# A change to a kernel

A Trainium2 kernel in Tile for eight cores. Each change is traced through the code before it is run; then its result is given, and at the end why.

## The reference

~~~python
import math
import jax, jax.numpy as jnp
from jax import lax
import numpy as np
D_MODEL = 1024
BATCH = 1
SEQ = 512
DEPTH = 2
N_MIXERS = 2
N_CONV = (DEPTH + 1) // 2
N_ATTN = DEPTH // 2
CONV_WIDTH = 31
N_HEADS = 8
HEAD_DIM = D_MODEL // (2 * N_HEADS)
V_DIM = 2 * HEAD_DIM
Q_BLOCK = 128
NUM_BUCKETS = 32
MAX_EXACT = NUM_BUCKETS // 2
MAX_DISTANCE = 128
D_FF = int(math.ceil(8 * D_MODEL / 3 / 256) * 256)
PLE_DIM = 256
EPS = 1e-6
kernel_name = "hybrid_conformer_diffattn_trunk"
def rms_norm(x, g):
    xf = x.astype(jnp.float32)
    y = xf * lax.rsqrt(jnp.mean(xf * xf, axis=-1, keepdims=True) + EPS)
    return (y * g.astype(jnp.float32)).astype(x.dtype)
def layer_norm(x, g, b):
    xf = x.astype(jnp.float32)
    mu = jnp.mean(xf, axis=-1, keepdims=True)
    xc = xf - mu
    var = jnp.mean(xc * xc, axis=-1, keepdims=True)
    y = xc * lax.rsqrt(var + EPS) * g.astype(jnp.float32) + b.astype(jnp.float32)
    return y.astype(x.dtype)
def conformer_conv(x, w_pw1, b_pw1, dw_w, dw_b, ln_g, ln_b, w_pw2, b_pw2):
    a = x @ w_pw1 + b_pw1
    u = a[..., :D_MODEL] * jax.nn.sigmoid(a[..., D_MODEL:])
    u = lax.conv_general_dilated(
        u, dw_w[:, None, :].astype(u.dtype), window_strides=(1,),
        padding=[(CONV_WIDTH - 1, 0)],
        dimension_numbers=("NWC", "WIO", "NWC"),
        feature_group_count=D_MODEL) + dw_b
    u = jax.nn.silu(layer_norm(u, ln_g, ln_b))
    return u @ w_pw2 + b_pw2
def t5_bucket(dist):
    n = jnp.maximum(dist, 0)
    is_small = n < MAX_EXACT
    nf = jnp.maximum(n, 1).astype(jnp.float32)
    large = MAX_EXACT + (jnp.log(nf / MAX_EXACT) / math.log(MAX_DISTANCE / MAX_EXACT)
                         * (NUM_BUCKETS - MAX_EXACT)).astype(jnp.int32)
    large = jnp.minimum(large, NUM_BUCKETS - 1)
    return jnp.where(is_small, n, large)
def diff_attention(x, w_qkv, q_g, k_g, lq1, lk1, lq2, lk2, sub_g, w_o, rel_bias, lambda_init):
    B, S, _ = x.shape
    qkv = x @ w_qkv
    q, k, v = jnp.split(qkv, 3, axis=-1)
    q = rms_norm(q.reshape(B, S, N_HEADS, 2, HEAD_DIM), q_g) * (HEAD_DIM ** -0.5)
    k = rms_norm(k.reshape(B, S, N_HEADS, 2, HEAD_DIM), k_g)
    v = v.reshape(B, S, N_HEADS, V_DIM)
    q = jnp.transpose(q, (0, 2, 3, 1, 4))
    k = jnp.transpose(k, (0, 2, 3, 1, 4))
    v = jnp.transpose(v, (0, 2, 1, 3))
    lam = (jnp.exp(jnp.sum(lq1.astype(jnp.float32) * lk1.astype(jnp.float32)))
           - jnp.exp(jnp.sum(lq2.astype(jnp.float32) * lk2.astype(jnp.float32)))
           + lambda_init)
    n_blk = S // Q_BLOCK
    qb = jnp.moveaxis(q.reshape(B, N_HEADS, 2, n_blk, Q_BLOCK, HEAD_DIM), 3, 0)
    k_pos = jnp.arange(S, dtype=jnp.int32)
    def block(args):
        q_blk, bi = args
        q_pos = bi * Q_BLOCK + jnp.arange(Q_BLOCK, dtype=jnp.int32)
        dist = q_pos[:, None] - k_pos[None, :]
        bias = jnp.transpose(rel_bias[t5_bucket(dist)], (2, 0, 1)).astype(jnp.float32)
        logits = jnp.einsum('bhcqd,bhckd->bhcqk', q_blk, k).astype(jnp.float32)
        logits = logits + bias[None, :, None]
        logits = jnp.where(dist >= 0, logits, -jnp.inf)
        probs = jax.nn.softmax(logits, axis=-1)
        w = probs[:, :, 0] - lam * probs[:, :, 1]
        return jnp.einsum('bhqk,bhkd->bhqd', w.astype(v.dtype), v)
    outs = lax.map(block, (qb, jnp.arange(n_blk, dtype=jnp.int32)))
    o = jnp.transpose(outs, (1, 0, 3, 2, 4)).reshape(B, S, N_HEADS, V_DIM)
    o = rms_norm(o, sub_g) * (1.0 - lambda_init)
    return o.reshape(B, S, N_HEADS * V_DIM) @ w_o
def swiglu(x, w_gate, w_up, w_down):
    return (jax.nn.silu(x @ w_gate) * (x @ w_up)) @ w_down
def setup_float32(seed: int = 0) -> dict:
    key = jax.random.key(0)
    ks = iter(jax.random.split(key, 64))
    f32 = jnp.float32
    def nrm(shape, scale):
        return jax.random.normal(next(ks), shape, f32) * scale
    def gain(shape):
        return 1.0 + nrm(shape, 0.05)
    D = D_MODEL
    return {
        "x": nrm((BATCH, SEQ, D), 1.0),
        "p": nrm((DEPTH, BATCH, SEQ, PLE_DIM), 1.0),
        "conv_norm_g": gain((N_CONV, D)),
        "conv_w_pw1": nrm((N_CONV, D, 2 * D), D ** -0.5),
        "conv_b_pw1": nrm((N_CONV, 2 * D), 0.02),
        "conv_dw_w": nrm((N_CONV, CONV_WIDTH, D), CONV_WIDTH ** -0.5),
        "conv_dw_b": nrm((N_CONV, D), 0.02),
        "conv_ln_g": gain((N_CONV, D)),
        "conv_ln_b": nrm((N_CONV, D), 0.02),
        "conv_w_pw2": nrm((N_CONV, D, D), D ** -0.5),
        "conv_b_pw2": nrm((N_CONV, D), 0.02),
        "attn_norm_g": gain((N_ATTN, D)),
        "attn_w_qkv": nrm((N_ATTN, D, 3 * D), D ** -0.5),
        "attn_q_norm_g": gain((N_ATTN, HEAD_DIM)),
        "attn_k_norm_g": gain((N_ATTN, HEAD_DIM)),
        "attn_lambda_q1": nrm((N_ATTN, HEAD_DIM), 0.1),
        "attn_lambda_k1": nrm((N_ATTN, HEAD_DIM), 0.1),
        "attn_lambda_q2": nrm((N_ATTN, HEAD_DIM), 0.1),
        "attn_lambda_k2": nrm((N_ATTN, HEAD_DIM), 0.1),
        "attn_sub_norm_g": gain((N_ATTN, V_DIM)),
        "attn_w_o": nrm((N_ATTN, D, D), D ** -0.5),
        "rel_bias": nrm((NUM_BUCKETS, N_HEADS), 0.5),
        "ffn_norm_g": gain((DEPTH, D)),
        "ffn_w_gate": nrm((DEPTH, D, D_FF), D ** -0.5),
        "ffn_w_up": nrm((DEPTH, D, D_FF), D ** -0.5),
        "ffn_w_down": nrm((DEPTH, D_FF, D), D_FF ** -0.5),
        "ple_norm_g": gain((DEPTH, D)),
        "ple_w_gate": nrm((DEPTH, D, D), D ** -0.5),
        "ple_w_proj": nrm((DEPTH, PLE_DIM, D), PLE_DIM ** -0.5),
    }
def reference_float32(x, p, conv_norm_g, conv_w_pw1, conv_b_pw1, conv_dw_w, conv_dw_b, conv_ln_g,
              conv_ln_b, conv_w_pw2, conv_b_pw2, attn_norm_g, attn_w_qkv, attn_q_norm_g,
              attn_k_norm_g, attn_lambda_q1, attn_lambda_k1, attn_lambda_q2, attn_lambda_k2,
              attn_sub_norm_g, attn_w_o, rel_bias, ffn_norm_g, ffn_w_gate, ffn_w_up, ffn_w_down,
              ple_norm_g, ple_w_gate, ple_w_proj):
    h = x
    for i in range(DEPTH):
        j = i // N_MIXERS
        if i % N_MIXERS == 0:
            u = rms_norm(h, conv_norm_g[j])
            h = h + conformer_conv(u, conv_w_pw1[j], conv_b_pw1[j], conv_dw_w[j], conv_dw_b[j],
                                   conv_ln_g[j], conv_ln_b[j], conv_w_pw2[j], conv_b_pw2[j])
        else:
            lambda_init = 0.8 - 0.6 * math.exp(-0.3 * i)
            u = rms_norm(h, attn_norm_g[j])
            h = h + diff_attention(u, attn_w_qkv[j], attn_q_norm_g[j], attn_k_norm_g[j],
                                   attn_lambda_q1[j], attn_lambda_k1[j], attn_lambda_q2[j],
                                   attn_lambda_k2[j], attn_sub_norm_g[j], attn_w_o[j],
                                   rel_bias, lambda_init)
        u = rms_norm(h, ffn_norm_g[i])
        h = h + swiglu(u, ffn_w_gate[i], ffn_w_up[i], ffn_w_down[i])
        gate = jax.nn.sigmoid(rms_norm(h, ple_norm_g[i]) @ ple_w_gate[i])
        h = h + gate * (p[i] @ ple_w_proj[i])
    return h
_drawn_inputs = setup_float32
def setup_float32(seed=0):
    import zlib
    import numpy as np
    out = dict(_drawn_inputs(seed))
    spreads = {}
    factors = {'conv_b_pw1': 3.077,
     'conv_ln_b': 3.371,
     'attn_q_norm_g': 3.123,
     'attn_k_norm_g': 3.233,
     'attn_lambda_k1': 2.939,
     'attn_lambda_k2': 4.573,
     'attn_sub_norm_g': 2.749,
     'ple_norm_g': 5.69}
    for name, (base, spread) in spreads.items():
        noise = np.random.default_rng([zlib.crc32(name.encode()), seed]).standard_normal(out[name].shape)
        drawn = base * np.exp(spread * noise) if base else spread * noise
        out[name] = __import__('jax').numpy.asarray(drawn.astype(out[name].dtype))
    for name, factor in factors.items():
        out[name] = (out[name] * factor).astype(out[name].dtype)
    return out
def setup_inputs():
    return {k: jnp.asarray(v).astype(jnp.bfloat16) for k, v in setup_float32(0).items()}
def reference(**inputs):
    out = reference_float32(**{k: v.astype(jnp.float32) for k, v in inputs.items()})
    return jax.tree.map(lambda v: v.astype(jnp.bfloat16), out)
~~~

## The kernel

This version passes the check below. Parts that the changes do not touch are left out, as marked.

~~~python
import contextlib
import math
import numpy as np
import concourse.bass as bass
from concourse import mybir
from concourse.masks import make_identity
AF = mybir.ActivationFunctionType
ALU = mybir.AluOpType
AX = mybir.AxisListType
BF = mybir.dt.bfloat16
F32 = mybir.dt.float32
H = mybir.dt.float16
I32 = mybir.dt.int32
MAGIC = 1597463007.0
RC = (1.876339316563275, -1.251581544281001, 0.37524306284942643)
G = [list(range(8))]
A8 = ("core_a", "core_b", "hbm")
EPS = 1e-6
LINIT = 0.8 - 0.6 * math.exp(-0.3 * 1)
NEG = -1.0e30
def input_shard_spec():
    return {
        "p": (None, None, A8, None),
        "conv_dw_w": (None, None, A8),
        "conv_dw_b": (None, A8),
        "rel_bias": (None, A8),
        "ffn_w_gate": (None, None, A8),
        "ffn_w_up": (None, None, A8),
        "ffn_w_down": (None, A8, None),
    }
def _onehot():
    n = np.arange(0, 512)
    nf = np.maximum(n, 1).astype(np.float32)
    large = 16 + (np.log(nf / np.float32(16)) / np.float32(math.log(8.0)) * np.float32(16)).astype(np.int32)
    large = np.minimum(large, 31)
    bucket = np.where(n < 16, n, large)
    oh = np.zeros((33, 640), np.float32)
    for i in range(640):
        d = 511 - i
        oh[bucket[d] if d >= 0 else 32, i] = 1.0
    import ml_dtypes
    return oh.astype(ml_dtypes.bfloat16)
def _bc(ap, n):
    return bass.AP(tensor=ap.tensor, offset=ap.offset, ap=[list(a) for a in ap.ap] + [[0, n]])
def _bcmid(ap, n):
    a = [list(x) for x in ap.ap]
    return bass.AP(tensor=ap.tensor, offset=ap.offset, ap=[a[0], [0, n]] + a[1:])
def kernel(tc, ins, outs):
    nc = tc.nc
    E = mybir.EngineType
    V, S, P, T = nc.vector, nc.scalar, nc.gpsimd, nc.tensor
    out = outs[0]
    with contextlib.ExitStack() as es:
        wp = es.enter_context(tc.sbuf_pool(name="w", bufs=1))
        ap_ = es.enter_context(tc.sbuf_pool(name="act", bufs=1))
        tp = es.enter_context(tc.sbuf_pool(name="tmp", bufs=2))
        pp = es.enter_context(tc.psum_pool(name="ps", bufs=8))
        dp = es.enter_context(tc.tile_pool(name="dr", bufs=1, space=bass.MemoryType.DRAM))
        def bank(shape=(128, 512), dt=F32):
            return pp.tile(list(shape), dt, name="bank", tag="bank")
        def dep_on(inst, dep, cls=mybir.DependencyClass.Sync):
            if dep is not None:
                tc.add_manual_dep(
                    inst.ins, dep.ins.name, mybir.DependencyInfo(cls, mybir.DependencyReason.DATA), reason="order"
                )
        def load(dst, src, dep=None):
            i = nc.sync.dma_start(out=dst, in_=src if isinstance(src, bass.AP) else src[:])
            dep_on(i, dep)
            return i
        SETS = {"exp": "natural_log_exp_and_others", "silu": "silu_and_others"}
        NOSYNC = mybir.DependencyClass.NoSync
        act_state = {"pre": S.preload_act_table_set(SETS["silu"]), "users": []}
        def act_set(name):
            pre = S.preload_act_table_set(SETS[name])
            for u in act_state["users"]:
                dep_on(pre, u, NOSYNC)
            act_state.update(pre=pre, users=[])
        def act(dst, src, func, **kw):
            i = S.activation(dst, src, func, **kw)
            if func in (AF.Ln, AF.Exp, AF.Silu, AF.Tanh):
                dep_on(i, act_state["pre"], NOSYNC)
                act_state["users"].append(i)
            return i
        pid = nc.sync.partition_id()
        early = wp.tile([128, 8, 1024], BF, name="early", tag="wpg")
        xt = [early[:, i, :] for i in range(4)]
        rA = wp.tile([128, 128], BF, name="rowsA")
        rB = wp.tile([128, 128], BF, name="rowsB")
        rC = wp.tile([8, 128], BF, name="rowsC")
        V.memset(rA[:], 0.0)
        rows = {"dw": 0, "db": 31, "lg": 32, "lb": 40, "b2": 48}
        def v8(a):
            return a.rearrange("(k c) -> k c", c=128)
        def xload(i):
            load(xt[i], ins["x"][0][i * 128 : (i + 1) * 128, :])
# ... lines 96 to 98 left out
        pw1 = wp.tile([128, 8, 2, 128], BF, name="pw1", tag="wpp")
        w1v = ins["conv_w_pw1"][0].rearrange("(k p) (t c) -> p k t c", p=128, t=2)
        brep = wp.tile([1, 2, 128], BF, name="brep")
# ... lines 102 to 110 left out
        xs = wp.tile([64, 1024], BF, name="xs")
        load(xs[:], ins["x"][0][bass.ds(pid * 64, 64), :])
        ident = wp.tile([128, 128], BF, name="ident")
        make_identity(nc, ident[:])
        identh = wp.tile([128, 128], H, name="identh")
        anti = wp.tile([128, 128], BF, name="anti")
        P.memset(anti[:], 0.0)
        P.affine_select(
            out=anti[:], in_=anti[:], compare_op=ALU.not_equal, fill=1.0, base=-127, pattern=[[1, 128]], channel_multiplier=1
        )
        id32 = wp.tile([128, 32], H, name="id32")
        def late_consts():
            for q in range(4):
                act(id32[q * 32 : q * 32 + 32, :], ident[q * 32 : q * 32 + 32, q * 32 : q * 32 + 32], AF.Copy)
            act(identh[:], ident[:], AF.Copy)
        warm = wp.tile([128, 512], BF, name="warm")
        V.memset(warm[:], 0.0)
        def spin(n, w=512):
            b = bank()
            for _ in range(n):
                T.matmul(b[:, 0:w], warm[:, 0:128], warm[:, 0:w], start=True, stop=True)
        bones = wp.tile([128, 128], BF, name="bones")
        P.memset(bones[:], 0.0)
        P.memset(bones[0:64, 0:64], 1.0)
        P.memset(bones[64:128, 64:128], 1.0)
        epst = wp.tile([128, 1], F32, name="epst")
        P.memset(epst[:], EPS)
        onesb = wp.tile([1, 128], BF, name="onesb")
        V.memset(onesb[:], 1.0)
        ones = wp.tile([128, 128], BF, name="ones")
        V.memset(ones[:], 1.0)
        onesh = wp.tile([128, 128], H, name="onesh")
        V.memset(onesh[:], 1.0)
        def rsqrt(dst, src, n, scale, bias=None):
            l = tp.tile([128, n], F32, name=f"ln{n}")
            act(l[:], src, AF.Ln, scale=scale, bias=epst[:] if bias is None else bias)
            return act(dst, l[:], AF.Exp, scale=-0.5)
        def vrsqrt(dst, v, n):
            y = tp.tile([128, n], F32, name=f"rsy{n}")
            V.tensor_scalar(y[:].bitcast(I32), v.bitcast(I32), -0.5, MAGIC, ALU.mult, ALU.add)
            t = tp.tile([128, n], F32, name=f"rst{n}")
            c = tp.tile([128, n], F32, name=f"rsc{n}")
            V.tensor_tensor(t[:], y[:], v, ALU.mult)
            V.tensor_tensor(t[:], t[:], y[:], ALU.mult)
            V.scalar_tensor_tensor(c[:], t[:], RC[1] / RC[2], t[:], ALU.add, ALU.mult)
            V.tensor_scalar(c[:], c[:], RC[2], RC[0], ALU.mult, ALU.add)
            V.tensor_tensor(dst, y[:], c[:], ALU.mult)
        vec = wp.tile([128, 128], F32, name="vecA")
        vech = wp.tile([128, 128], H, name="vecAh")
        vcg = wp.tile([128, 8], F32, name="vcg")
        def cv(nm, n=8):
            return vec[:, rows[nm] : rows[nm] + n]
        def cvh(nm, n=8):
            return vech[:, rows[nm] : rows[nm] + n]
        upad = [ap_.tile([128, 288], H, name=f"upad{i}") for i in range(2)]
        V.memset(upad[0][:, 0:30], 0.0)
        brepf = ap_.tile([128, 2, 128], BF, name="brepf")
        wdg = ap_.tile([128, 31, 32], H, name="wdg")
        xTs = [ap_.tile([128, 8, 128], H, name=f"xT{i}", tag=["rcv0", "rcv2", "rcv4", "ev0True"][i]) for i in range(4)]
        sx = ap_.tile([128, 4], F32, name="sx")
        rx = ap_.tile([128, 4], F32, name="rx")
        def xstat(i):
            j = tp.tile([128, 1024], BF, name="sqx", tag="vq")
            act(j[:], xt[i], AF.Square, accum_out=sx[:, i : i + 1])
        def xprep(i):
            b = bank((128, 8, 128), BF)
            for k in range(8):
                T.transpose(b[:, k, :], xt[i][:, k * 128 : (k + 1) * 128], ident[:])
            for f in range(2):
                sl = slice(4 * f, 4 * f + 4)
                V.tensor_tensor(xTs[i][:, sl, :], b[:, sl, :], _bc(vcg[:, sl], 128), ALU.mult)
        def glu_mm(q):
            ps = bank((128, 256))
            for k in range(8):
                T.matmul(
                    ps[:],
                    xTs[q][:, k, :],
                    pw1[:, k, :, :].rearrange("p t c -> p (t c)"),
                    start=(k == 0),
                    stop=(k == 7),
                )
            return ps
        def glu(q, ps):
            ag = tp.tile([128, 2, 128], F32, name="ag", tag="rq")
# ... lines 195 to 202 left out
            t = tp.tile([128, 128], H, name="sgx")
            act(t[:], ag[:, 1, :], AF.Tanh, scale=0.5)
            u = tp.tile([128, 128], H, name="u")
            V.scalar_tensor_tensor(u[:], t[:], 1.0, ag[:, 0, :], ALU.add, ALU.mult)
            return u
        def glu_tr(q, u):
            b = bank((128, 128), H)
            T.transpose(b[:], u[:], identh[:])
            o = 30 + 128 * (q % 2)
            V.tensor_copy(upad[q // 2][:, o : o + 128], b[:])
            if q == 1:
                act(upad[1][:, 0:30], b[:, 98:128], AF.Copy)
        def conv(hv):
            ps = pcs[hv] = [bank() for _ in range(4)]
            for t in range(8):
                for i in range(4):
                    for j in range(4):
# ... lines 220 to 229 left out
                        )
        def conv_out(hv):
            for i in range(4):
                if i % 2:
                    act(parts[hv][i // 2][:, i % 2, :], pcs[hv][i][:, 0:256], AF.Copy)
                else:
                    V.tensor_copy(parts[hv][i // 2][:, i % 2, :], pcs[hv][i][:, 0:256])
        def conv_sum(hv):
            pc = bank((128, 256))
            for i in range(4):
                T.matmul(pc[i * 32 : i * 32 + 32, :], id32[:], parts[hv][i // 2][:, i % 2, :], start=True, stop=True, skip_group_check=True)
            h = 256 * hv
            V.tensor_scalar(cs[:, h : h + 128], pc[:, 0:128], 0.5, cv("db", 1), ALU.mult, ALU.add)
            act(cs[:, h + 128 : h + 256], pc[:, 128:256], AF.Identity, scale=0.5, bias=cv("db", 1))
        cs = ap_.tile([128, 512], H, name="cs")
        h0 = ap_.tile([128, 8, 64], F32, name="h0")
        parts = [
            [ap_.tile([128, 2, 256], H, name=f"part{hv}{i}", tag=["snd0", "snd2", "snd4", "hid"][2 * hv + i]) for i in range(2)]
# ... lines 248 to 259 left out
        vx = ap_.tile([128, 4], F32, name="vx")
# ... lines 261 to 297 left out
        def wload(name, src, k, n, dep, chunk=2):
            tag = {"wo": "pw2", "pw2": "pw2"}.get(name, name.rstrip("01"))
            t = wp.tile([128, k, n], BF, name=name, tag=tag)
            sv = src[0 : k * 128, :].rearrange("(k p) n -> p k n", p=128)
            for a in range(0, k, chunk):
                load(t[:, a : a + chunk, :], sv[:, a : a + chunk, :], dep)
            return t
        pw2 = wload("pw2", ins["conv_w_pw2"][0], 8, 1024, None)
        cr = ap_.tile([128, 8, 64], H, name="cr")
        def a2a(dst, src):
            with tc.collective(replica_groups=G, shared_outs=[dst], sems=1) as cc:
                inc = cc.remote_dma_broadcast_einops(dst, src, remote_sem=cc.sems[0], rearrange="R p S f -> S p R f")
                cc.wait_inc(cc.sems[0], inc, acquire=[dst])
        a2a(cr[:], cs[:].rearrange("p (s f) -> p s f", s=8))
        def sum_bcast(ps, src, w=None):
            for k in range(8):
                i = T.matmul(ps, (w or ones)[:], src[:, k, :], start=(k == 0), stop=(k == 7))
            return i
        def ffn_weights(l, dep, dep2, dep0=None):
            wg = wload(f"wg{l}", ins["ffn_w_gate"][l], 8, 352, dep0, 8)
            wu = wload(f"wu{l}", ins["ffn_w_up"][l], 8, 352, dep, 8)
            wd = wp.tile([128, 3, 1024], BF, name=f"wd{l}", tag="wd")
            load(wd[:, 0:2, :], ins["ffn_w_down"][l][0:256, :].rearrange("(k p) n -> p k n", p=128), dep2)
            load(wd[0:96, 2, :], ins["ffn_w_down"][l][256:352, :], dep2)
            return wg, wu, wd
        pm1 = bank((128, 64))
        first = sum_bcast(pm1[:], cr, onesh)
        sqc = tp.tile([128, 8, 64], BF, name="sq")
        act(sqc[:, 0:4, :], cr[:, 0:4, :], AF.Square)
        V.tensor_tensor(sqc[:, 4:8, :], cr[:, 4:8, :], cr[:, 4:8, :], ALU.mult)
        pm2 = bank((128, 64))
        sum_bcast(pm2[:], sqc)
        ffw = [ffn_weights(0, first, first), None]
        P.memset(rB[:], 0.0)
        load(rB[0:8, :], v8(ins["attn_norm_g"][0]))
# ... lines 333 to 337 left out
        load(rB[42:43, :], ins["attn_sub_norm_g"])
        for i, nm in enumerate(["q1", "k1", "q2", "k2"]):
            load(rB[64 + i : 65 + i, 0:64], ins[f"attn_lambda_{nm}"])
        mu = ap_.tile([128, 64], H, name="mu")
        V.tensor_scalar(mu[:], pm1[:], 1.0 / 1024, None, ALU.mult)
        m2 = ap_.tile([128, 64], F32, name="m2")
        V.scalar_tensor_tensor(m2[:], pm1[:], 1.0 / 1024, mu[:], ALU.mult, ALU.mult)
        vv = ap_.tile([128, 64], F32, name="vv")
        V.scalar_tensor_tensor(vv[:], pm2[:], 1.0 / 1024, m2[:], ALU.mult, ALU.subtract)
        V.tensor_scalar(vv[:], vv[:], 0.0, EPS, ALU.max, ALU.add)
        rl = ap_.tile([128, 64], H, name="rl")
        xg = ap_.tile([128, 8, 64], H, name="xg")
        V.tensor_tensor(xg[:], cr[:], _bcmid(mu[:], 8), ALU.subtract)
        vrsqrt(rl[:], vv[:], 64)
        ys = ap_.tile([128, 8, 64], H, name="ys")
        yn = [tp.tile([128, 4, 64], H, name=f"y{hf}") for hf in range(2)]
        for hf in (1, 0):
            V.tensor_tensor(yn[hf][:], xg[:, 4 * hf : 4 * hf + 4, :], _bcmid(rl[:], 4), ALU.mult)
        for k in range(4, 8):
            act(ys[:, k, :], yn[1][:, k - 4, :], AF.Silu, scale=cv("lg")[:, k : k + 1], bias=cv("lb")[:, k : k + 1])
        for k in range(4):
            V.tensor_scalar(yn[0][:, k, :], yn[0][:, k, :], cv("lg")[:, k : k + 1], cv("lb")[:, k : k + 1], ALU.mult, ALU.add)
        act(ys[:, 0:4, :], yn[0][:], AF.Silu)
        vecB = wp.tile([128, 128], F32, name="vecB")
        pv = bank((128, 128), BF)
        T.transpose(pv[:], rB[:], ident[:])
        V.tensor_copy(vecB[:], pv[:])
        def gB(o, n=8):
            return vecB[:, o : o + n]
        NP = 4
        def proj_resid(w, a, hres, nm):
            h = ap_.tile([128, 8, 64], F32, name=nm)
            for j in range(NP):
                ps = bank((128, 2, 64))
                for d in range(2):
                    for k in range(8):
                        dd = 2 * j + d
                        T.matmul(ps[:, d, :], w[:, k, dd * 128 : (dd + 1) * 128], a[:, k, :], start=(k == 0), stop=(k == 7))
                sl = slice(2 * j, 2 * j + 2)
                V.tensor_tensor(h[:, sl, :], ps[:], hres[:, sl, :], ALU.add)
            return h
        def norm_send(h, g, nm, want_v=False):
            hg = [ap_.tile([128, 2, 64], H, name=f"{nm}hg{j}", tag=f"hg{j}") for j in range(NP)]
            ev = [ap_.tile([128, 8, 2, 64], H, name=f"{nm}ev{j}", tag=f"ev{j}{nm != 'at'}") for j in range(NP)]
            sq = tp.tile([128, 8, 64], BF, name="sq")
            for j in range(NP):
                sl = slice(2 * j, 2 * j + 2)
                V.tensor_tensor(hg[j][:], h[:, sl, :], _bc(g[:, sl], 64), ALU.mult)
                act(sq[:, sl, :], h[:, sl, :], AF.Square)
            pm = bank((128, 64))
            sum_bcast(pm[:], sq)
            nst = 2 if want_v else 1
            st = ap_.tile([128, nst, 64], H, name=nm + "st")
            v = tp.tile([128, 64], F32, name="vst")
            V.tensor_scalar(v[:], pm[:], 1.0 / 1024, EPS, ALU.mult, ALU.add)
            if want_v:
                V.tensor_scalar(st[:, 1, :].bitcast(BF), v[:], 64.0 * EPS, None, ALU.mult)
            vrsqrt(st[:, 0, :], v[:], 64)
            est = ap_.tile([128, 8, nst, 64], H, name=nm + "est")
            with tc.collective(replica_groups=G, shared_outs=[e[:] for e in ev] + [est[:]], sems=NP + 1) as cc:
                incs = []
                for j in range(NP):
                    incs.append(
                        cc.remote_dma_broadcast_einops(ev[j][:], hg[j][:], remote_sem=cc.sems[j], repeat="R p d t -> S p R d t")
                    )
                incs.append(
                    cc.remote_dma_broadcast_einops(est[:], st[:], remote_sem=cc.sems[NP], repeat="R p d t -> S p R d t")
                )
                for j in range(NP):
                    cc.wait_inc(cc.sems[j], incs[j], acquire=[ev[j][:]])
                cc.wait_inc(cc.sems[NP], incs[NP], acquire=[est[:]])
            return ev, est
        def rhs(ev, k):
            return ev[k // 2][:, :, k % 2, :]
        def tok(t):
            return t.rearrange("p (r t) -> p r t", r=8)
        def ple_weights(l, dep):
            pt = wp.tile([64, 256], BF, name=f"p{l}")
            load(pt[:], ins["p"][l][0], dep)
            wpp = wload(f"wpp{l}", ins["ple_w_proj"][l], 2, 1024, dep)
            wpg = wload(f"wpg{l}", ins["ple_w_gate"][l], 8, 1024, dep)
            return wpg, wpp, pt
        def ple_proj(l, w):
# ... lines 421 to 424 left out
            pT = ap_.tile([128, 2, 64], BF, name=f"pT{l}")
            V.tensor_copy(pT[:], b[:])
            ps = bank((128, 8, 64))
            for d in range(8):
                for k in range(2):
                    T.matmul(ps[:, d, :], wpp[:, k, d * 128 : (d + 1) * 128], pT[:, k, :], start=(k == 0), stop=(k == 1))
            pr = ap_.tile([128, 8, 64], H, name=f"pr{l}")
            V.tensor_scalar(pr[:], ps[:], 0.5, None, ALU.mult)
            return pr
        PIECES = [(0, 2), (2, 4), (4, 6), (6, 7), (7, 8)]
        def ffn_ple(l, h, ev, est, hook, odt):
            wg, wu, wd = ffw[l]
            rb = est[:, :, 0, :]
            hid = ap_.tile([128, 3, 512], H, name=f"hid{l}", tag="hid")
            M = [128, 128, 96]
            for m in range(3):
# ... lines 441 to 449 left out
                gn = tp.tile([128, 512], H, name="gn")
                V.tensor_tensor(tok(gn[0:mm, :]), tok(a[0:mm, :]), rb[0:mm], ALU.mult)
                sg = tp.tile([128, 512], H, name="sg")
                act(sg[0:mm, :], gn[0:mm, :], AF.Silu)
                un = tp.tile([128, 512], H, name="un")
                V.tensor_tensor(tok(un[0:mm, :]), tok(b[0:mm, :]), rb[0:mm], ALU.mult)
                V.tensor_tensor(hid[0:mm, m, :], un[0:mm, :], sg[0:mm, :], ALU.mult)
            snd = [ap_.tile([128, b - a, 512], H, name=f"snd{l}{a}", tag=f"snd{a}") for a, b in PIECES]
            rcv = [ap_.tile([128, 8, b - a, 64], H, name=f"rcv{l}{a}", tag=f"rcv{a}") for a, b in PIECES]
            for half in range(2):
# ... lines 460 to 471 left out
                for dd in range(4):
# ... lines 473 to 480 left out
                    else:
                        act(o, bk[dd][:], AF.Copy)
            with tc.collective(replica_groups=G, shared_outs=[r[:] for r in rcv], sems=len(PIECES)) as cc:
                incs = [
# ... lines 485 to 496 left out
            h2 = ap_.tile([128, 8, 64], F32, name=f"h2{l}", tag="h2")
            hp = ap_.tile([128, 8, 64], F32, name=f"hp{l}", tag="hp")
            hg = ap_.tile([128, 8, 64], H, name=f"phg{l}", tag="phg")
            sq = tp.tile([128, 8, 64], BF, name="sq")
# ... lines 501 to 503 left out
            for j, (a, b) in enumerate(PIECES):
                ps = bank((128, 2, 64))
                sl = slice(a, b)
                for r in range(8):
                    T.matmul(ps[:, 0 : b - a, :], identh[:], rcv[j][:, r, :, :], start=(r == 0), stop=(r == 7))
                V.tensor_tensor(h2[:, sl, :], ps[:, 0 : b - a, :], h[:, sl, :], ALU.add)
                V.tensor_tensor(hg[:, sl, :], h2[:, sl, :], _bc(g[:, sl], 64), ALU.mult)
                act(sq[:, sl, :], h2[:, sl, :], AF.Square)
                for k in range(a, b):
                    T.matmul(pm[:], ones[:], sq[:, k, :], start=(k == 0), stop=(k == 7))
                for k in range(a, b):
                    for d in range(8):
                        T.matmul(
                            pz[d // 4][:, d % 4, :],
                            wpg[:, k, d * 128 : (d + 1) * 128],
                            hg[:, k, :],
                            start=(k == 0 and d % 4 == 0),
                            stop=(k == 7),
                            skip_group_check=True,
                        )
                V.tensor_tensor(hp[:, sl, :], h2[:, sl, :], pr[:, sl, :], ALU.add)
            rz = tp.tile([128, 64], F32, name="rz")
            vz = tp.tile([128, 64], F32, name="vst")
            V.tensor_scalar(vz[:], pm[:], 1.0 / 1024, EPS, ALU.mult, ALU.add)
            vrsqrt(rz[:], vz[:], 64)
            h3 = ap_.tile([128, 8, 64], odt, name=f"h3{l}")
            for hf in range(2):
                sl = slice(hf * 4, hf * 4 + 4)
                z = tp.tile([128, 4, 64], H, name="z")
                V.tensor_tensor(z[:], pz[hf][:], _bcmid(rz[:], 4), ALU.mult)
                t = tp.tile([128, 4, 64], H, name="zt")
                act(t[:], z[:], AF.Tanh, scale=0.5)
                q = tp.tile([128, 4, 64], H, name="zq")
                V.tensor_tensor(q[:], t[:], pr[:, sl, :], ALU.mult)
                V.tensor_tensor(h3[:, sl, :], q[:], hp[:, sl, :], ALU.add)
            return h3
        h1 = proj_resid(pw2, ys, h0, "h1")
        ev, est = norm_send(h1, gB(8), "f0")
        att = {}
        def hook0(dep):
            w = ple_weights(0, dep)
            wq = wp.tile([128, 8, 3, 128], BF, name="wqkv")
            sv = ins["attn_w_qkv"][0].rearrange("(k p) (t c) -> p k t c", p=128, t=3)
            for t in range(3):
                load(wq[:, :, t, :], sv[:, :, t, bass.ds(pid * 128, 128)], dep)
            att["wq"] = wq
            oh = wp.tile([33, 640], BF, name="oh")
            load(oh[:], nc.inline_tensor(_onehot(), name="onehot_dist")[:])
            tab = wp.tile([33, 1], BF, name="tab")
            V.memset(tab[:], NEG)
            load(tab[0:32, :], ins["rel_bias"])
            rv = wp.tile([1, 640], BF, name="rv")
            for a, n in ((0, 512), (512, 128)):
                b = bank((1, 512))
                T.matmul(b[:, 0:n], tab[:], oh[:, a : a + n], start=True, stop=True)
                V.tensor_copy(rv[:, a : a + n], b[:, 0:n])
            rvd = dp.tile([640], BF, name="rvd")
            load(rvd[:].unsqueeze(0), rv[:])
            tb = wp.tile([128, 512], BF, name="tb")
            rva = rvd[:]
            load(tb[:], bass.AP(tensor=rva.tensor, offset=rva.offset, ap=[[1, 128], [1, 512]]))
            att["tb"] = tb
            lp = wp.tile([64, 2], F32, name="lp")
            V.tensor_tensor(lp[:, 0:1], vecB[0:64, 64:65], vecB[0:64, 65:66], ALU.mult)
            V.tensor_tensor(lp[:, 1:2], vecB[0:64, 66:67], vecB[0:64, 67:68], ALU.mult)
            att["lp"] = lp
            return w
        h3 = ffn_ple(0, h1, ev, est, hook0, F32)
        ev, est = norm_send(h3, gB(0), "at", want_v=True)
        act_set("exp")
        onesf = wp.tile([64, 128], F32, name="onesf")
        V.memset(onesf[:], 1.0)
        pl = bank((128, 2))
        T.matmul(pl[:], onesf[:], att["lp"][:], start=True, stop=True)
        el = wp.tile([128, 2], F32, name="el")
        act(el[:], pl[:], AF.Exp)
        coef = wp.tile([128, 2], F32, name="coef")
        V.memset(coef[:, 0:1], 1.0)
        V.tensor_scalar(coef[:, 1:2], el[:, 1:2], el[:, 0:1], -LINIT, ALU.subtract, ALU.add)
        gq = wp.tile([128, 1], F32, name="gq")
        V.tensor_scalar(gq[:], gB(40, 1), 0.125, None, ALU.mult)
        gk = gB(41, 1)
        gs = wp.tile([128, 1], F32, name="gs")
        V.tensor_scalar(gs[:], gB(42, 1), 1.0 - LINIT, None, ALU.mult)
        wq, tb = att["wq"], att["tb"]
        pq, pk, pvv = bank(), bank(), bank()
        for k in range(8):
            for ps, t in ((pq, 0), (pk, 1)):
                first = T.matmul(tok(ps[:]), wq[:, k, t, :], rhs(ev, k), start=(k == 0), stop=(k == 7))
        wo = wload("wo", ins["attn_w_o"][0], 8, 1024, first)
        ffw[1] = ffn_weights(1, first, first, first)
        evr = ap_.tile([1, 8, 64], BF, name="evr")
        V.tensor_copy(evr[:], est[0:1, :, 1, :].bitcast(BF))
        qk = []
        for ps, g, nm in ((pq, gq[:], "q"), (pk, gk, "k")):
            sq = tp.tile([128, 512], BF, name="sqq")
            act(sq[:], ps[:], AF.Square)
            b = bank()
            T.matmul(b[:], ones[0:1, :], evr[:].rearrange("p r t -> p (r t)"), start=True, stop=False)
            T.matmul(b[:], bones[:], sq[:], start=False, stop=True)
            r = tp.tile([128, 512], F32, name="rq")
            rsqrt(r[:], b[:], 512, 1.0 / 64, 0.0)
            n = ap_.tile([128, 512], H, name=nm + "n")
            V.scalar_tensor_tensor(n[:], ps[:], g, r[:], ALU.mult, ALU.mult)
            qk.append(n)
        for k in range(8):
            T.matmul(tok(pvv[:]), wq[:, k, 2, :], rhs(ev, k), start=(k == 0), stop=(k == 7))
        qn, kn = qk
        vT = ap_.tile([128, 512], H, name="vT")
        V.tensor_tensor(tok(vT[:]), tok(pvv[:]), est[:, :, 0, :], ALU.mult)
        lg = {}
        def logits(qt):
            n = (qt + 1) * 128
            for c in range(2):
                b = bank()
                T.matmul(b[:, 0:n], anti[:], tb[:, 512 - n : 512], start=True, stop=False)
                T.matmul(
                    b[:, 0:n],
                    qn[c * 64 : c * 64 + 64, qt * 128 : qt * 128 + 128],
                    kn[c * 64 : c * 64 + 64, 0:n],
                    start=False,
                    stop=True,
                )
                lg[qt, c] = b
        po = {}
        on = ap_.tile([128, 512], H, name="on")
        pr_ = {}
        def soft(qt):
            n = (qt + 1) * 128
            nm = tp.tile([128, 2], F32, name="nm")
            sm = tp.tile([128, 2], F32, name="sm")
            es_ = []
            for c in range(2):
                b = lg[qt, c]
                V.tensor_reduce(nm[:, c : c + 1], b[:, 0:n], AX.X, ALU.max, negate=True)
                e = tp.tile([128, 512], H, name=f"e{c}")
                act(e[:, 0:n], b[:, 0:n], AF.Exp, bias=nm[:, c : c + 1], accum_out=sm[:, c : c + 1])
                es_.append(e)
            ri = tp.tile([128, 2], F32, name="ri")
            V.reciprocal(ri[:], sm[:])
            dg = []
            for c in range(2):
                d = tp.tile([128, 128], H, name=f"dg{c}")
                V.tensor_scalar(d[:], identh[:], ri[:, c : c + 1], coef[:, c : c + 1], ALU.mult, ALU.mult)
                dg.append(d)
            pr_[qt] = (es_, dg)
        def combine(qt):
            es_, dg = pr_[qt]
            wps = bank((128, 4, 128))
            for kt in range(qt + 1):
                for c in range(2):
                    T.matmul(wps[:, kt, :], es_[c][:, kt * 128 : kt * 128 + 128], dg[c][:], start=(c == 0), stop=(c == 1))
            ws = tp.tile([128, 4, 128], H, name="ws")
            if qt % 2:
                act(ws[:, 0 : qt + 1, :], wps[:, 0 : qt + 1, :], AF.Copy)
            else:
                V.tensor_copy(ws[:, 0 : qt + 1, :], wps[:, 0 : qt + 1, :])
            if qt // 2 not in po:
                po[qt // 2] = bank((128, 256))
            for kt in range(qt + 1):
                T.matmul(
                    po[qt // 2][:, (qt % 2) * 128 : (qt % 2) * 128 + 128],
                    vn[:, kt, :],
                    ws[:, kt, :],
                    start=(kt == 0),
                    stop=(kt == qt),
                )
        def subnorm(hf):
            p_ = po[hf]
            sq = tp.tile([128, 256], BF, name="sqo")
            act(sq[:], p_[:], AF.Square)
            b = bank((128, 256))
            T.matmul(b[:], ones[:], sq[:], start=True, stop=True)
            r = tp.tile([128, 256], F32, name="ro")
            rsqrt(r[:], b[:], 256, 1.0 / 128)
            V.scalar_tensor_tensor(on[:, hf * 256 : hf * 256 + 256], p_[:], gs[:], r[:], ALU.mult, ALU.mult)
        logits(3)
        b = bank((128, 4, 128), H)
        for i in range(4):
            T.transpose(b[:, i, :], vT[:, i * 128 : (i + 1) * 128], identh[:])
        vn = ap_.tile([128, 4, 128], H, name="vn")
        V.tensor_copy(vn[:], b[:])
        soft(3)
        logits(2)
        soft(2)
        combine(3)
        logits(1)
        soft(1)
        combine(2)
        logits(0)
        soft(0)
        subnorm(1)
        combine(1)
        combine(0)
        subnorm(0)
        orc = ap_.tile([128, 8, 64], H, name="orc")
        a2a(orc[:], on[:].rearrange("p (s f) -> p s f", s=8))
        act_set("silu")
        h4 = proj_resid(wo, orc, h3, "h4")
        ev, est = norm_send(h4, gB(16), "f1")
        h6 = ffn_ple(1, h4, ev, est, lambda dep: ple_weights(1, dep), BF)
        falls = []
        fts = []
        for j in range(NP):
# ... lines 708 to 710 left out
            ft = ap_.tile([64, 256], BF, name=f"ft{j}", tag=["snd0", "snd2", "snd4", "hid"][j])
            V.tensor_copy(ft[:], b[:])
            fts.append(ft)
            falls.append(wp.tile([64, 8, 256], BF, name=f"fall{j}", tag=["wg", "wu", "wd", "pw2"][j])[:])
        with tc.collective(replica_groups=G, shared_outs=falls, sems=NP) as cc:
# ... lines 716 to 726 left out
~~~

## The check

Each version is built for the chip and then run in the instruction-level simulator with its race detector on. The run must end, and the outputs must be finite and agree with the reference within bounds. A version can fail by a data race, a semaphore race, a deadlock, NaN or inf, wrong values, a read of memory that it has not written, or a refusal by the build. The simulator fills memory that was never written with NaN and refuses most reads of bytes that still belong to an earlier tile. Tile gives a tile its slot at its first write; tiles of one tag take their slots in the order in which the code first writes them, while other ready work may be reordered; a deadlock over slots is found when the kernel is built. The race detector takes semaphore waits and drains, with what follows from them, as order. Queue order serves between TensorE's matmuls and transposes, except in the row-tile case below; on another engine it does not order a compute instruction's write after an earlier compute instruction's read, whatever the distance. It also counts as data races, when nothing orders them, two engines on one PSUM bank and 32-partition quadrant, reads included; two matmuls from different row tiles of one tiling mode into one bank and quadrant; and two Pool instructions in which different Q7 cores both read or both write the same 16 partitions, the cores being counted from each operand's start partition. A wait on an engine's compute instruction covers its earlier compute instructions. Most reads of SBUF or PSUM bytes last written under another tensor's name are refused, padding included.

## Change 1, to the kernel above

~~~diff
--- before.py
+++ after.py
@@ -135,6 +135,10 @@
         P.memset(bones[64:128, 64:128], 1.0)
         epst = wp.tile([128, 1], F32, name="epst")
         P.memset(epst[:], EPS)
+        def spin_on(n, t, w):
+            b = bank()
+            for _ in range(n):
+                T.matmul(b[:, 0:w], warm[:, 0:128], t, start=True, stop=True)
         onesb = wp.tile([1, 128], BF, name="onesb")
         V.memset(onesb[:], 1.0)
         ones = wp.tile([128, 128], BF, name="ones")
@@ -365,6 +369,7 @@
         def gB(o, n=8):
             return vecB[:, o : o + n]
         NP = 4
+        att = {}
         def proj_resid(w, a, hres, nm):
             h = ap_.tile([128, 8, 64], F32, name=nm)
             for j in range(NP):
@@ -384,6 +389,7 @@
                 sl = slice(2 * j, 2 * j + 2)
                 V.tensor_tensor(hg[j][:], h[:, sl, :], _bc(g[:, sl], 64), ALU.mult)
                 act(sq[:, sl, :], h[:, sl, :], AF.Square)
+            att["hg"] = hg
             pm = bank((128, 64))
             sum_bcast(pm[:], sq)
             nst = 2 if want_v else 1
@@ -533,13 +539,14 @@
                 V.tensor_tensor(z[:], pz[hf][:], _bcmid(rz[:], 4), ALU.mult)
                 t = tp.tile([128, 4, 64], H, name="zt")
                 act(t[:], z[:], AF.Tanh, scale=0.5)
+                if l == 0:
+                    spin_on(5, z[:], 256)
                 q = tp.tile([128, 4, 64], H, name="zq")
                 V.tensor_tensor(q[:], t[:], pr[:, sl, :], ALU.mult)
                 V.tensor_tensor(h3[:, sl, :], q[:], hp[:, sl, :], ALU.add)
             return h3
         h1 = proj_resid(pw2, ys, h0, "h1")
         ev, est = norm_send(h1, gB(8), "f0")
-        att = {}
         def hook0(dep):
             w = ple_weights(0, dep)
             wq = wp.tile([128, 8, 3, 128], BF, name="wqkv")
@@ -586,116 +593,190 @@
         gs = wp.tile([128, 1], F32, name="gs")
         V.tensor_scalar(gs[:], gB(42, 1), 1.0 - LINIT, None, ALU.mult)
         wq, tb = att["wq"], att["tb"]
-        pq, pk, pvv = bank(), bank(), bank()
+        attn = tc.manual_schedule(engines={E.Activation, E.DVE, E.PE})
+        attn.__enter__()
+        spin_on(1, att["hg"][3][:], 128)
+        spin(9)
+        X = [bank((128, 2, 256)) for _ in range(2)]
+        pvv = bank()
         for k in range(8):
-            for ps, t in ((pq, 0), (pk, 1)):
-                first = T.matmul(tok(ps[:]), wq[:, k, t, :], rhs(ev, k), start=(k == 0), stop=(k == 7))
+            for hv in range(2):
+                for t in range(2):
+                    first = T.matmul(
+                        X[hv][:, t, :].rearrange("p (r t) -> p r t", r=4),
+                        wq[:, k, t, :],
+                        ev[k // 2][:, 4 * hv : 4 * hv + 4, k % 2, :],
+                        start=(k == 0 and t == 0),
+                        stop=(k == 7),
+                        skip_group_check=True,
+                    )
         wo = wload("wo", ins["attn_w_o"][0], 8, 1024, first)
         ffw[1] = ffn_weights(1, first, first, first)
-        evr = ap_.tile([1, 8, 64], BF, name="evr")
-        V.tensor_copy(evr[:], est[0:1, :, 1, :].bitcast(BF))
-        qk = []
-        for ps, g, nm in ((pq, gq[:], "q"), (pk, gk, "k")):
+        qn = [ap_.tile([128, 256], H, name=f"qn{i}") for i in range(2)]
+        kn = [ap_.tile([128, 256], H, name=f"kn{i}") for i in range(2)]
+        sqq, pb, rr = {}, {}, {}
+        def qk_sq(hv):
             sq = tp.tile([128, 512], BF, name="sqq")
-            act(sq[:], ps[:], AF.Square)
-            b = bank()
-            T.matmul(b[:], ones[0:1, :], evr[:].rearrange("p r t -> p (r t)"), start=True, stop=False)
-            T.matmul(b[:], bones[:], sq[:], start=False, stop=True)
-            r = tp.tile([128, 512], F32, name="rq")
-            rsqrt(r[:], b[:], 512, 1.0 / 64, 0.0)
-            n = ap_.tile([128, 512], H, name=nm + "n")
-            V.scalar_tensor_tensor(n[:], ps[:], g, r[:], ALU.mult, ALU.mult)
-            qk.append(n)
-        for k in range(8):
-            T.matmul(tok(pvv[:]), wq[:, k, 2, :], rhs(ev, k), start=(k == 0), stop=(k == 7))
-        qn, kn = qk
-        vT = ap_.tile([128, 512], H, name="vT")
-        V.tensor_tensor(tok(vT[:]), tok(pvv[:]), est[:, :, 0, :], ALU.mult)
-        lg = {}
+            if hv:
+                xc = tp.tile([128, 512], BF, name="xc")
+                V.tensor_copy(xc[:], X[hv][:])
+                V.tensor_tensor(sq[:], xc[:], xc[:], ALU.mult)
+            else:
+                act(sq[:], X[hv][:], AF.Square)
+            sqq[hv] = sq
+        def qk_sum(hv):
+            b = bank((128, 2, 256))
+            e_ = est[0:1, 4 * hv : 4 * hv + 4, 1, :].bitcast(BF)
+            for t in range(2):
+                T.matmul(
+                    b[:, t, :].rearrange("p (r t) -> p r t", r=4), ones[0:1, :], e_, start=(t == 0), stop=False, skip_group_check=True
+                )
+            T.matmul(b[:], bones[:], sqq[hv][:], start=False, stop=True, skip_group_check=True)
+            pb[hv] = b
+        def qk_rs(hv):
+            r = tp.tile([128, 2, 256], F32, name="rq")
+            rsqrt(r[:].rearrange("p t c -> p (t c)"), pb[hv][:].rearrange("p t c -> p (t c)"), 512, 1.0 / 64, 0.0)
+            rr[hv] = r
+        def qk_n(hv):
+            V.scalar_tensor_tensor(qn[hv][:], X[hv][:, 0, :], gq[:], rr[hv][:, 0, :], ALU.mult, ALU.mult)
+            V.scalar_tensor_tensor(kn[hv][:], X[hv][:, 1, :], gk, rr[hv][:, 1, :], ALU.mult, ALU.mult)
+        qk_sq(1)
+        qk_sq(0)
+        for k in range(3):
+            T.matmul(tok(pvv[:]), wq[:, k, 2, :], rhs(ev, k), start=(k == 0), stop=False)
+        qk_sum(0)
+        qk_sum(1)
+        for k in range(3, 8):
+            T.matmul(tok(pvv[:]), wq[:, k, 2, :], rhs(ev, k), start=False, stop=(k == 7))
+        qk_rs(0)
+        qk_rs(1)
+        qk_n(0)
+        lg, pr_, wss, po = {}, {}, {}, {}
+        on = ap_.tile([128, 512], H, name="on")
         def logits(qt):
             n = (qt + 1) * 128
             for c in range(2):
                 b = bank()
-                T.matmul(b[:, 0:n], anti[:], tb[:, 512 - n : 512], start=True, stop=False)
-                T.matmul(
-                    b[:, 0:n],
-                    qn[c * 64 : c * 64 + 64, qt * 128 : qt * 128 + 128],
-                    kn[c * 64 : c * 64 + 64, 0:n],
-                    start=False,
-                    stop=True,
-                )
+                T.matmul(b[:, 0:n], anti[:], tb[:, 512 - n : 512], start=True, stop=False, skip_group_check=True)
+                for kh in range(0, n, 256):
+                    m = min(n - kh, 256)
+                    T.matmul(
+                        b[:, kh : kh + m],
+                        qn[qt // 2][c * 64 : c * 64 + 64, (qt % 2) * 128 : (qt % 2) * 128 + 128],
+                        kn[kh // 256][c * 64 : c * 64 + 64, 0:m],
+                        start=False,
+                        stop=(kh + m == n),
+                        skip_group_check=True,
+                    )
                 lg[qt, c] = b
-        po = {}
-        on = ap_.tile([128, 512], H, name="on")
-        pr_ = {}
-        def soft(qt):
+        def mx(qt):
             n = (qt + 1) * 128
-            nm = tp.tile([128, 2], F32, name="nm")
-            sm = tp.tile([128, 2], F32, name="sm")
-            es_ = []
+            pr_[qt] = []
             for c in range(2):
-                b = lg[qt, c]
-                V.tensor_reduce(nm[:, c : c + 1], b[:, 0:n], AX.X, ALU.max, negate=True)
-                e = tp.tile([128, 512], H, name=f"e{c}")
-                act(e[:, 0:n], b[:, 0:n], AF.Exp, bias=nm[:, c : c + 1], accum_out=sm[:, c : c + 1])
-                es_.append(e)
+                nm = tp.tile([128, 1], F32, name=f"nm{c}", bufs=4)
+                V.tensor_reduce(nm[:], lg[qt, c][:, 0:n], AX.X, ALU.max, negate=True)
+                pr_[qt].append(nm)
+        def ex(qt):
+            n = (qt + 1) * 128
+            sm = tp.tile([128, 2], F32, name="sm", bufs=4)
+            r = []
+            for c in range(2):
+                e = ap_.tile([128, n], H, name=f"e{c}{qt}")
+                act(e[:, 0:n], lg[qt, c][:, 0:n], AF.Exp, bias=pr_[qt][c][:], accum_out=sm[:, c : c + 1])
+                r.append(e)
+            pr_[qt] = (r, sm)
+        def dgs(qt):
+            es_, sm = pr_[qt]
             ri = tp.tile([128, 2], F32, name="ri")
             V.reciprocal(ri[:], sm[:])
+            V.tensor_tensor(ri[:], ri[:], coef[:], ALU.mult)
             dg = []
             for c in range(2):
-                d = tp.tile([128, 128], H, name=f"dg{c}")
-                V.tensor_scalar(d[:], identh[:], ri[:, c : c + 1], coef[:, c : c + 1], ALU.mult, ALU.mult)
+                d = tp.tile([128, 128], H, name=f"dg{c}", bufs=4)
+                V.tensor_scalar(d[:], identh[:], ri[:, c : c + 1], None, ALU.mult)
                 dg.append(d)
             pr_[qt] = (es_, dg)
-        def combine(qt):
+        def comb(qt):
             es_, dg = pr_[qt]
-            wps = bank((128, 4, 128))
+            b = bank((128, 4, 128))
             for kt in range(qt + 1):
                 for c in range(2):
-                    T.matmul(wps[:, kt, :], es_[c][:, kt * 128 : kt * 128 + 128], dg[c][:], start=(c == 0), stop=(c == 1))
+                    T.matmul(b[:, kt, :], es_[c][:, kt * 128 : kt * 128 + 128], dg[c][:], start=(c == 0), stop=(c == 1))
+            wss[qt] = b
+        def wsc(qt):
+            b = wss[qt]
             ws = tp.tile([128, 4, 128], H, name="ws")
-            if qt % 2:
-                act(ws[:, 0 : qt + 1, :], wps[:, 0 : qt + 1, :], AF.Copy)
+            if qt == 0:
+                V.tensor_copy(ws[:, 0, :], b[:, 0, :])
+            elif qt < 3:
+                act(ws[:, 0 : qt + 1, :], b[:, 0 : qt + 1, :], AF.Copy)
             else:
-                V.tensor_copy(ws[:, 0 : qt + 1, :], wps[:, 0 : qt + 1, :])
+                V.tensor_copy(ws[:, 0:2, :], b[:, 0:2, :])
+                act(ws[:, 2:4, :], b[:, 2:4, :], AF.Copy)
+            wss[qt] = ws
+        def pv(qt):
             if qt // 2 not in po:
                 po[qt // 2] = bank((128, 256))
             for kt in range(qt + 1):
                 T.matmul(
                     po[qt // 2][:, (qt % 2) * 128 : (qt % 2) * 128 + 128],
                     vn[:, kt, :],
-                    ws[:, kt, :],
+                    wss[qt][:, kt, :],
                     start=(kt == 0),
                     stop=(kt == qt),
                 )
-        def subnorm(hf):
-            p_ = po[hf]
+        so = {}
+        def sub_sq(hf):
             sq = tp.tile([128, 256], BF, name="sqo")
-            act(sq[:], p_[:], AF.Square)
+            act(sq[:], po[hf][:], AF.Square)
             b = bank((128, 256))
             T.matmul(b[:], ones[:], sq[:], start=True, stop=True)
+            so[hf] = b
+        def sub_n(hf):
             r = tp.tile([128, 256], F32, name="ro")
-            rsqrt(r[:], b[:], 256, 1.0 / 128)
-            V.scalar_tensor_tensor(on[:, hf * 256 : hf * 256 + 256], p_[:], gs[:], r[:], ALU.mult, ALU.mult)
+            rsqrt(r[:], so[hf][:], 256, 1.0 / 128)
+            V.scalar_tensor_tensor(on[:, hf * 256 : hf * 256 + 256], po[hf][:], gs[:], r[:], ALU.mult, ALU.mult)
+        logits(1)
+        vT = ap_.tile([128, 512], H, name="vT")
+        V.tensor_tensor(tok(vT[:]), tok(pvv[:]), est[:, :, 0, :], ALU.mult)
+        qk_n(1)
+        bt = bank((128, 4, 128), H)
+        for i in range(4):
+            T.transpose(bt[:, i, :], vT[:, i * 128 : (i + 1) * 128], identh[:])
+        vn = ap_.tile([128, 4, 128], H, name="vn")
+        act(vn[:], bt[:], AF.Copy)
+        mx(1)
         logits(3)
-        b = bank((128, 4, 128), H)
-        for i in range(4):
-            T.transpose(b[:, i, :], vT[:, i * 128 : (i + 1) * 128], identh[:])
-        vn = ap_.tile([128, 4, 128], H, name="vn")
-        V.tensor_copy(vn[:], b[:])
-        soft(3)
+        ex(1)
+        mx(3)
         logits(2)
-        soft(2)
-        combine(3)
-        logits(1)
-        soft(1)
-        combine(2)
+        dgs(1)
+        ex(3)
+        comb(1)
+        mx(2)
+        wsc(1)
+        pv(1)
         logits(0)
-        soft(0)
-        subnorm(1)
-        combine(1)
-        combine(0)
-        subnorm(0)
+        dgs(3)
+        ex(2)
+        comb(3)
+        mx(0)
+        wsc(3)
+        pv(3)
+        ex(0)
+        dgs(2)
+        comb(2)
+        dgs(0)
+        wsc(2)
+        pv(2)
+        sub_sq(1)
+        comb(0)
+        wsc(0)
+        pv(0)
+        sub_n(1)
+        sub_sq(0)
+        sub_n(0)
+        attn.__exit__(None, None, None)
         orc = ap_.tile([128, 8, 64], H, name="orc")
         a2a(orc[:], on[:].rearrange("p (s f) -> p s f", s=8))
         act_set("silu")
~~~

### Trace

1. The diff, hunk by hunk.
   - `spin_on(n, t, w)` is added. It takes one `bank()` and runs `n` matmuls of `warm` against `t`.
   - `att = {}` moves above `proj_resid`.
   - `norm_send` stores `att["hg"] = hg`.
   - In `ffn_ple`, layer 0 calls `spin_on(5, z[:], 256)` for each half.
   - Attention is wrapped in `tc.manual_schedule` for Activation, DVE and PE. `spin_on(1, att["hg"][3][:], 128)` and `spin(9)` open it.
   - `pq`, `pk` become `X[0..1]`, each (128,2,256), one bank per token half. `qn`, `kn` are split by half, and `evr` is gone.
   - Softmax is split into `mx`, `ex`, `dgs`, `comb`, `wsc`, `pv`, `sub_sq`, `sub_n`, with `bufs=4` on `nm`, `sm`, `dg` and one `e` tile per (c, qt).

2. Names. Is `att` or `hg` read before it is bound? `norm_send` first runs at `h1` ("f0"), after `att = {}`. The "at" call rebinds `att["hg"]` before the attention code. `hg[3]` is written by `V.tensor_tensor(hg[j][:], ...)` for j=3, under that name. The next writer of tag `hg3` is "f1", later in program order, so its slot waits on this read. The function `pv` shadows the earlier bank variable `pv`, whose last use was the copy to `vecB`. Closed.

3. Warm matmuls. `warm` is zero bf16. `z` and `hg[3]` are fp16, written in full before the call. bf16 stationary against fp16 moving already occurs in `wpg` against `hg`. Outputs are 512 B and 1024 B of one bank, never read. Zero times finite values makes no NaN.

4. Accumulation in `X`. For hv=0, k=0: t=0 has `start=True` and clears the bits of the bank, then writes columns 0-255. t=1 has `start=False`, finds columns 256-511 clear and overwrites. At k=3 both add, and k=7 stops. hv=1 lives in the other bank. The Trainium skill's PSUM page gives this idiom: `first_mm` only on the first matmul in the bank, with disjoint columns for the second group. Both groups are correct.

5. `qk_sum(0)`: t=0 clears and writes the epsilon row on columns 0-255, t=1 overwrites 256-511, and `bones` adds over all 512. `sqq` is laid out as t then 256 tokens, which matches `b`. The `est` operand is [1,4,64] at partition 0 with step 128 elements per r. `st[:, 1, :].bitcast(BF)` wrote those bytes, they were broadcast into `est`, and they are read as bf16. The removed `evr` copy only made them dense.

6. Index check of `logits`. X[hv] takes r from 4·hv to 4·hv+3, so tokens 256·hv onward. qt=1: n=256, one piece, `qn[0]` columns 128-255, `kn[0]`. qt=2: n=384, pieces 256 and 128, `qn[1]` columns 0-127, `kn[0]` and `kn[1][0:128]`. qt=3: n=512, two pieces of 256. qt=0: one piece of 128. The bias matmul with `start=True` covers 0:n, so every piece adds. `logits(1)` precedes `qk_n(1)` but uses only half 0; `logits(3)` follows it. Both pieces of one c use the same row tile.

7. PSUM slots: can a first write find all eight banks held by tiles whose last reader comes later? In PE order the two spin banks free themselves. X0, X1, pvv, pb0, pb1, lg1×2 make 7. `bt` follows `vT`, and makes at most 8 even if none were freed, though pb and X0 are read before. lg3×2 come after `qk_n(1)`, which frees X1; with lg1×2, bt and lg3×2, 5 are live. lg2×2 makes 7, or less once `vn` has read bt. `comb(1)` needs `dgs(1)`, hence `ex(1)`, so lg1 is free: lg3, lg2, b1 are 5, and po[0] makes 6. lg0×2 comes after `wsc(1)`: lg3, lg2, po0, lg0 are 7. `comb(3)` follows `ex(3)`: 6, and po[1] 7. `comb(2)`, `sub_sq(1)`, `comb(0)`, `sub_sq(0)` stay below 8. No cycle.

8. SBUF slots under a fixed order. `ws` has two: order 1, 3, 2, 0. ws(2) reuses ws(1), read by `pv(1)` earlier; ws(0) reuses ws(3), read by `pv(3)` earlier. `ri` has two and is consumed inside `dgs`. `dg`, `nm`, `sm` have four for four q-tiles. `sqq`, `rq`, `ln512` have two for two halves. Every dependency points backwards in written order, so three engines in written order cannot wait in a circle.

9. Space. Growth: `e` tiles 5120 B against 4096 B, `dg` +1024 B, `xc` +2048 B, `evr` gone. About 3 KB; the total cannot be formed with lines left out.

10. PSUM collisions. `wsc(3)` reads one bank from DVE (`b[:, 0:2, :]`) and ACT (`b[:, 2:4, :]`). Could both run at once? The tile is one tensor, and same-bank accesses of two engines within a tensor are serialized by the bank-level dependency tracking. The same covers `mx` then `ex`, and `sub_sq` on ACT followed by `sub_n` on DVE. `po[0]`: `pv(1)` fills columns 128-255 and finishes; `pv(0)` then clears bits and writes columns 0-127, with the data of the other half kept. `sub_sq(0)` follows both.

11. Values. `ri` times `coef` gives 1/s and -λ/s, then the scaled identity: the same product as before, rounded once more in fp32. `xc` rounds half 1 to bf16 before squaring, a fraction of a percent, averaged over 64 terms. `rsqrt` with bias 0.0 is unchanged because the epsilon arrives by matmul. The exp set stays loaded from `act_set("exp")` until `act_set("silu")`, which follows the block.

12. Operand shapes. `act(sq[:], X[hv][:], ...)`, `V.tensor_copy(xc[:], X[hv][:])` and the `bones` matmul pair a [128,512] operand with a [128,2,256] one; `spin_on` pairs [128,128] with [128,2,64]. Element counts agree (512, 128, 256) and both sides are contiguous, so the hardware streams match. The Trainium skill does not say whether a builder demands equal ranks. `qk_rs` flattens explicitly, which leaves a residual doubt and no printed refusal.

13. Weight loads. `first` is now the last X matmul (hv=1, t=1, k=7). `wo` takes tag `pw2`, whose readers ended in `proj_resid`. The DMA queue is outside the manual engines and waits only on earlier work.

14. Forecast. No certain fault is found. The riskiest new access is the paired DVE and ACT read of one bank in `wsc(3)`, closed by the dependency tracking on that single tile. The remaining risk is a build refusal over the mixed ranks of step 12. A pass is expected.

Verdict before the run: it passes the check (chance of passing: 73 in 100).

### Result

The version passed the check.

## Why change 1 passed

A near version gave wrong values:

~~~text
AssertionError: relative error 5.990452e-01 > 2e-2
assert 0.5990452129222837 < 0.02
~~~

From that version to this one (the hunks that bear on the fault; 9 others are left out):

~~~diff
--- before.py
+++ after.py
@@ -612,14 +615,14 @@
         qn = [ap_.tile([128, 256], H, name=f"qn{i}") for i in range(2)]
         kn = [ap_.tile([128, 256], H, name=f"kn{i}") for i in range(2)]
-        sqq, pb, rr = [], [], []
+        sqq, pb, rr = {}, {}, {}
         def qk_sq(hv):
             sq = tp.tile([128, 512], BF, name="sqq")
             if hv:
-                xc = tp.tile([128, 512], BF, name="xc", tag="e0")
+                xc = tp.tile([128, 512], BF, name="xc")
                 V.tensor_copy(xc[:], X[hv][:])
                 V.tensor_tensor(sq[:], xc[:], xc[:], ALU.mult)
             else:
                 act(sq[:], X[hv][:], AF.Square)
-            sqq.append(sq)
+            sqq[hv] = sq
         def qk_sum(hv):
             b = bank((128, 2, 256))
@@ -630,9 +633,9 @@
                 )
             T.matmul(b[:], bones[:], sqq[hv][:], start=False, stop=True, skip_group_check=True)
-            pb.append(b)
+            pb[hv] = b
         def qk_rs(hv):
             r = tp.tile([128, 2, 256], F32, name="rq")
             rsqrt(r[:].rearrange("p t c -> p (t c)"), pb[hv][:].rearrange("p t c -> p (t c)"), 512, 1.0 / 64, 0.0)
-            rr.append(r)
+            rr[hv] = r
         def qk_n(hv):
             V.scalar_tensor_tensor(qn[hv][:], X[hv][:, 0, :], gq[:], rr[hv][:, 0, :], ALU.mult, ALU.mult)
~~~

The place that could most easily have broken is the bookkeeping of the two token halves. The code calls `qk_sq(1)` before `qk_sq(0)`, then `qk_sum(0)` before `qk_sum(1)`. The line that keeps this right is `sqq[hv] = sq`, with `sqq, pb, rr = {}, {}, {}`: the sum matmul reads `sqq[hv][:]` and gets its own half.

The near version had `sqq.append(sq)`, and the two call orders are not among the differing lines printed. So list entry 0 held half 1's squares and entry 1 half 0's. `qk_sum(0)` added half 1's squares to half 0's epsilon row, and `qk_n(0)` scaled token i's q and k by a reciprocal rms taken from the squares of token i+256, and the other way round. Every access is ordered and finite, so only the comparison sees it: `relative error 5.990452e-01 > 2e-2`. `pb.append(b)` and `rr.append(r)` were harmless, since those calls run in order 0, 1. The dropped `tag="e0"` only moves `xc` to slots of its own; reuse of a shared slot is ordered, so that line does not explain wrong values.

The deciding rule is in the code: a list indexed by `hv` is right only when appended in `hv` order. The change from that list to the dictionary alone was not run.

On a chip. No chip run of this version is shown, and a pass in the simulator leaves that open.

The trace in hindsight. The forecast was right, but no step closed the half order. Step 5 came nearest: "`sqq` is laid out as t then 256 tokens, which matches `b`" checks layout, not which half is stored, though `qk_sq(1)` runs first.

Step 11 is false in "rounded once more in fp32". Before, identity 1 times `ri` was exact and the product with `coef` rounded once; now `ri` times `coef` rounds once and the product with 1 is exact. The VectorE computes in fp32 both times.

Step 14 names `wsc(3)` as riskiest; the near version went wrong at the halves instead, and its message reports only wrong values. The pass settles, for the build, step 12's doubt over mixed ranks, step 9's unformed space total and the slot order of steps 7 and 8.

To carry over. When a change splits work into halves held in a container and produces them in another order than it consumes them, check that each entry is stored under its own index, not by order of arrival.
